# A change to a kernel

A Trainium2 kernel in Tile for eight cores. Each change is traced through the code before it is run; then its result is given, and at the end why.

## The inputs

From the reference program:

~~~python
D_MODEL = 1024
BATCH = 1
SEQ = 512
DEPTH = 1
GM_WIDTH = D_MODEL // 2
GM_GROUPS = 8
GM_CHUNK = 128
DIL_PAIRS = ((128, 1), (512, 4), (2048, 16))
N_DIL = len(DIL_PAIRS)
HEADS_PER_GROUP = 8
HEAD_DIM = 64
ATT_WIDTH = HEADS_PER_GROUP * HEAD_DIM
N_ATT_HEADS = N_DIL * HEADS_PER_GROUP
ATT_BLOCK = 128
NEG_INF = -1e30
REL_BUCKETS = 32
REL_MAX_EXACT = 16
REL_MAX_DIST = 2048
N_EXPERTS = 32
TOP_K = 4
D_EXPERT = D_MODEL
SWIGLU_LIMIT = 7.0
SWIGLU_ALPHA = 1.702
MOE_BLOCK = 128
DN_ALPHA = (2 * DEPTH) ** 0.25
DN_BETA = (8 * DEPTH) ** -0.25
LN_EPS = 1e-5
UV_COLS = 2 * GM_WIDTH
QKV_COLS = N_DIL * 3 * ATT_WIDTH
GATE_COLS = 2 * D_MODEL
IN_COLS = UV_COLS + QKV_COLS + GATE_COLS
kernel_name = "hybrid_gmlp_dilated_attn_moe_deepnorm"
_first_inputs = setup_float32
_narrow_inputs = setup_float32
~~~

The reference program's inputs, by name, type and shape, before any split over the cores:

~~~text
x: bfloat16 [1, 512, 1024]
c: bfloat16 [1, 1024]
w_ada: bfloat16 [1, 1024, 6144]
b_ada: bfloat16 [1, 6144]
w_in: bfloat16 [1, 1024, 7680]
gm_ln_g: bfloat16 [1, 512]
gm_ln_b: bfloat16 [1, 512]
gm_w_s: bfloat16 [1, 8, 128, 128]
gm_b_s: bfloat16 [1, 8, 128]
w_branch_a: bfloat16 [1, 512, 1024]
w_branch_b: bfloat16 [1, 512, 1024]
w_out: bfloat16 [1, 1024, 1024]
rel_bias: bfloat16 [32, 24]
ln1_g: bfloat16 [1, 1024]
ln1_b: bfloat16 [1, 1024]
w_router: bfloat16 [1, 1024, 32]
b_router: bfloat16 [1, 32]
w_gate: bfloat16 [1, 32, 1024, 1024]
b_gate: bfloat16 [1, 32, 1024]
w_up: bfloat16 [1, 32, 1024, 1024]
b_up: bfloat16 [1, 32, 1024]
w_down: bfloat16 [1, 32, 1024, 1024]
b_down: bfloat16 [1, 32, 1024]
ln2_g: bfloat16 [1, 1024]
ln2_b: bfloat16 [1, 1024]
~~~

## The kernel

This version passes the check below. Lines that stand in the diff are not repeated here, as marked.

~~~python
import math
import numpy as np
import ml_dtypes
import concourse.bass as bass
from concourse import mybir
BF = mybir.dt.bfloat16
F32 = mybir.dt.float32
AF = mybir.ActivationFunctionType
OP = mybir.AluOpType
AX = mybir.AxisListType
ALPHA = 2.0 ** 0.25
EPS = 1e-5
GROUPS = [list(range(8))]
ALL8 = ("core_a", "core_b", "hbm")
GRP = ("core_a", "core_b")
def input_shard_spec():
    return {
        "w_ada": (None, None, ALL8),
        "b_ada": (None, ALL8),
        "gm_ln_g": (None, ALL8),
        "gm_ln_b": (None, ALL8),
        "gm_w_s": (None, ALL8, None, None),
        "gm_b_s": (None, ALL8, None),
        "w_gate": (None, GRP, None, "hbm"),
        "w_up": (None, GRP, None, "hbm"),
        "w_down": (None, GRP, "hbm", None),
        "b_gate": (None, GRP, "hbm"),
        "b_up": (None, GRP, "hbm"),
    }
def _bucket(d):
    d = np.asarray(d)
    df = np.float32(d)
    large = 16 + (np.log(np.maximum(df, np.float32(16.0)) / np.float32(16.0)) / np.float32(math.log(128.0)) * np.float32(16.0))
    large = np.minimum(large.astype(np.int32), 31)
    return np.where(d < 16, d, large)
def _bias_onehots():
    def build(dist, valid):
        oh = np.zeros((33, len(dist)), np.float32)
        b = _bucket(np.maximum(dist, 0))
        for i in range(len(dist)):
            if valid[i]:
                oh[b[i], i] = 1.0
            else:
                oh[32, i] = 1.0
        return oh
    d0 = 511 - np.arange(1023)
    v0 = build(d0, (d0 >= 0) & (d0 <= 128))
    d1 = 127 - np.arange(255)
    v1 = build(d1 * 4, d1 >= 0)
    v2 = build(d1 * 4, (d1 >= 0) & (d1 % 4 == 0))
    pad = np.zeros((33, 1), np.float32)
    return np.concatenate([v0, pad, v1, pad, v2, pad], axis=1)
def kernel(tc, ins, outs):
    nc = tc.nc
    PE, DVE, ACT, POOL, SP = nc.tensor, nc.vector, nc.scalar, nc.gpsimd, nc.sync
    pid = nc.partition_id()
    eye = np.eye(128, dtype=np.float32)
    tril = np.tril(np.ones((128, 128), np.float32))
    cst = np.concatenate([eye, tril.T, np.ones((128, 128), np.float32), eye[::-1]], axis=1).astype(ml_dtypes.bfloat16)
    c_bf = nc.inline_tensor(cst, name="cst_bf")
    pair = np.zeros((128, 128), np.float32)
    for a in range(128):
        pair[a, a] = 0.5
        pair[a, a ^ 64] = 0.5
    c_f32 = nc.inline_tensor(np.concatenate([eye, pair], axis=1), name="cst_f32")
    c_oh = nc.inline_tensor(_bias_onehots().astype(ml_dtypes.bfloat16), name="cst_oh")
    vec_d = nc.dram_tensor("vec_d", [1536], BF)
    mod_d = nc.dram_tensor("mod_d", [48, 128], BF)
    w_d = nc.dram_tensor("w_d", [512, 32], F32)
# ... lines 70 to 84 stand in the diff
        SP.dma_start(out=c_row[:], in_=ins["c"][0].rearrange("(k p) -> k p", p=128))
        ACT.dma_start(out=cb[:], in_=c_bf[:, :])
        cf = pool.tile([128, 256], F32, name="cf")
        ACT.dma_start(out=cf[:], in_=c_f32[:, :])
# ... lines 89 to 101 stand in the diff
            src = w_in[0, k * 128:k * 128 + 128, 0:5632].rearrange("p (j c) -> p j c", c=512)[:, :, bass.ds(pid * 64, 64)]
            SP.dma_start(out=win[:, k, :, :], in_=src)
        for k in range(8):
            src = w_in[0, k * 128:k * 128 + 128, 5632:7680].rearrange("p (j c) -> p j c", c=1024)[:, :, bass.ds(pid * 128, 128)]
            SP.dma_start(out=wga[:, k, :, :], in_=src)
        tab = p1.tile([33, 3], BF, name="tab")
        DVE.memset(tab[32:33, :], -1e30)
        POOL.dma_start(out=tab[0:32, :], in_=ins["rel_bias"].rearrange("b (g h) -> b g h", h=8)[:, :, bass.ds(pid, 1)].rearrange("b g h -> b (g h)"), allow_slow_non_contiguous=True)
        oh = p1.tile([33, 1536], BF, name="oh")
        ACT.dma_start(out=oh[:], in_=c_oh[:, :])
        ws_n = p1.tile([128, 128], BF, name="ws_n")
        ACT.dma_start(out=ws_n[:], in_=ins["gm_w_s"][0, 0])
        bs_row = p1.tile([1, 128], BF, name="bs_row")
        ACT.dma_start(out=bs_row[:], in_=ins["gm_b_s"][0])
        gmg = p1.tile([128, 64], BF, name="gmg")
# ... lines 117 to 127 stand in the diff
                SP.dma_start(out=xo[h * 64 + t * 16:h * 64 + t * 16 + 16, :], in_=ins["x"][0, bass.ds(pid * 16 + t * 128, 16), h * 512:h * 512 + 512])
        lnv = pool.tile([128, 4, 512], BF, name="lnv")
        for i, nm in enumerate(("ln1_g", "ln1_b", "ln2_g", "ln2_b")):
            for h in range(2):
                SP.dma_start(out=lnv[h * 64:h * 64 + 64, i, :], in_=ins[nm][0, h * 512:h * 512 + 512].partition_broadcast(64))
        wrt = p1.tile([128, 8, 32], BF, name="wrt")
        SP.dma_start(out=wrt[:], in_=ins["w_router"][0].rearrange("(k p) e -> p k e", p=128))
        brt = p1.tile([1, 32], BF, name="brt")
        SP.dma_start(out=brt[:], in_=ins["b_router"][:, :])
        bdn = pool.tile([32, 1024], BF, name="bdn")
        SP.dma_start(out=bdn[:], in_=ins["b_down"][0])
        bgu_r = pool.tile([64, 128], BF, name="bgu_r")
        SP.dma_start(out=bgu_r[0:32, :], in_=ins["b_gate"][0].rearrange("e (m p) -> (e m) p", p=128))
        SP.dma_start(out=bgu_r[32:64, :], in_=ins["b_up"][0].rearrange("e (m p) -> (e m) p", p=128))
        cps = ps.tile([128, 8], BF, name="cps", tag="m0")
        PE.transpose(cps[:], c_row[:], ident[0:8, 0:8])
        cth = p1.tile([128, 8], F32, name="cth")
        csl = p1.tile([128, 8], BF, name="csl")
        ACT.activation(cth[:], cps[:], AF.Tanh, scale=0.5)
        DVE.scalar_tensor_tensor(cth[:], cth[:], 1.0, cps[:], OP.add, OP.mult)
        DVE.tensor_scalar(csl[:], cth[:], 0.5, None, OP.mult)
        mps = ps.tile([128, 6], F32, name="mps", tag="m1")
        PE.matmul(mps[:], lhsT=b_row[:], rhs=ident[0:6, 0:6], start=True, stop=False, skip_group_check=True)
        for k in range(8):
            for j in range(6):
                PE.matmul(mps[:, j:j + 1], lhsT=wada[:, k, j * 128:j * 128 + 128], rhs=csl[:, k:k + 1], start=False, stop=(k == 7 and j == 5), skip_group_check=True)
        mine = p1.tile([128, 6], F32, name="mine")
        DVE.tensor_copy(mine[:], mps[:])
        modT = pool.tile([128, 8, 6], F32, name="modT")
        with tc.collective(replica_groups=GROUPS, shared_outs=[modT[:]], sems=1) as cc:
            (s,) = cc.sems
            cc.remote_dma_broadcast_einops(modT[:], mine[:], remote_sem=s, repeat="R p f -> S p R f")
            cc.wait_inc(s, 16, acquire=[modT[:]])
        mt = modT[:].rearrange("p r f -> p (r f)")
        sc1 = p1.tile([128, 8], F32, name="sc1")
        DVE.tensor_scalar(sc1[:], mt[:, 8:16], 1.0, None, OP.add)
        mrp = ps.tile([48, 128], F32, name="mrp", tag="m0")
        PE.matmul(mrp[:], lhsT=mt, rhs=identf, start=True, stop=True)
        mrow = p1.tile([48, 128], BF, name="mrow")
        DVE.tensor_copy(mrow[:], mrp[:])
        SP.dma_start(out=mod_d[:, :], in_=mrow[:])
        modv = pool.tile([128, 4, 512], BF, name="modv")
# ... lines 170 to 175 stand in the diff
            PE.matmul(vp[:, 0:n], lhsT=tab[:, g:g + 1], rhs=oh[:, o:o + n], start=True, stop=True)
            DVE.tensor_copy(vrow[:, o:o + n], vp[:, 0:n])
        SP.dma_start(out=vec_d[:].unsqueeze(0), in_=vrow[:])
        B0 = p1.tile([128, 4, 512], BF, name="B0")
        B12 = p1.tile([128, 2, 128], BF, name="B12")
        va = vec_d[:]
# ... lines 182 to 188 stand in the diff
                DVE.bn_stats(stt[:, h, :], x[:, t, h * 512:h * 512 + 512])
            mv = p1.tile([128, 2], F32, name="mv", tag="mv", bufs=2)
# ... lines 191 to 201 stand in the diff
            else:
                ACT.activation(hT[:, k, :], src, AF.Identity, bias=mt[:, k:k + 1], scale=sc1[:, k:k + 1])
        def perm(ap):
            return ap.rearrange("p (l r) -> p r l", r=4)
        vgp = ps.tile([128, 4, 64], F32, name="vgp", tag="mm", bufs=2)
        for t in range(4):
            for k in range(8):
                PE.matmul(vgp[:, t, :], lhsT=hT[:, k, t * 128:t * 128 + 128], rhs=win[:, k, 1, :], start=(k == 0), stop=(k == 7))
        vg = p1.tile([128, 4, 64], F32, name="vg")
        ACT.activation(vg[:], vgp[:], AF.Gelu_apprx_tanh)
        vst = p1.tile([128, 4, 2], F32, name="vst")
        for t in range(4):
            st6 = p1.tile([128, 6], F32, name="st6", tag="st6", bufs=2)
            DVE.bn_stats(st6[:], vg[:, t, :])
            DVE.bn_aggr(vst[:, t, :], st6[:])
        vsa = p1.tile([128, 8, 8], F32, name="vsa")
        with tc.collective(replica_groups=GROUPS, shared_outs=[vsa[:]], sems=1) as cc:
            (s,) = cc.sems
            cc.remote_dma_broadcast_einops(vsa[:], vst[:].rearrange("p a b -> p (a b)"), remote_sem=s, repeat="R p f -> S p R f")
            cc.wait_inc(s, 16, acquire=[vsa[:]])
        up = ps.tile([64, 512], F32, name="up", tag="mm", bufs=2)
        for k in range(8):
            PE.matmul(up[:], lhsT=win[:, k, 0, :], rhs=hT[:, k, :], start=(k == 0), stop=(k == 7))
        uT = p1.tile([64, 512], BF, name="uT")
        ACT.activation(uT[:], up[:], AF.Gelu_apprx_tanh)
        gsend = p1.tile([128, 2, 512], BF, name="gsend")
        for a in range(2):
# ... lines 229 to 235 stand in the diff
        with tc.collective(replica_groups=GROUPS, shared_outs=[grecv[:]], sems=1) as cc:
# ... lines 237 to 244 stand in the diff
                PE.matmul(qp[:], lhsT=win[:, k, 2 + 3 * g:4 + 3 * g, :].rearrange("p a b -> p (a b)"), rhs=hT[:, k, :], start=(k == 0), stop=(k == 7))
            ACT.activation(qT[:, g, :].rearrange("p (r l) -> p r l", r=4), perm(qp[0:64, :]), AF.Copy, scale=0.125)
            if g == 0:
                DVE.tensor_copy(kT[:, g, :], qp[64:128, :])
            else:
                DVE.tensor_copy(kT[:, g, :].rearrange("p (r l) -> p r l", r=4), perm(qp[64:128, :]))
        V = p1.tile([128, 3, 4, 64], BF, name="V")
        for g in range(3):
            vp_ = ps.tile([128, 4, 64], F32, name="vp_", tag="mm", bufs=2)
            for t in range(4):
                for k in range(8):
# ... lines 256 to 264 stand in the diff
            for g in (1, 2):
                PE.matmul(S[:, 384 + 128 * g:512 + 128 * g], lhsT=qT[:, g, r * 128:r * 128 + 128], rhs=kT[:, g, r * 128:r * 128 + 128], start=False, stop=True, skip_group_check=True)
            nm = p1.tile([128, 1], F32, name="nm", tag="nm", bufs=2)
            DVE.reduce_max(nm[:], S[:, 0:768], axis=AX.X, negate=True)
            P = p1.tile([128, 6, 128], BF, name="P", tag="P", bufs=2)
            den = p1.tile([128, 1], F32, name="den", tag="den", bufs=2)
            ACT.activation(P[:].rearrange("p a b -> p (a b)"), S[:, 0:768], AF.Exp, bias=nm[:], accum_out=den[:])
            rd = p1.tile([128, 1], F32, name="rd", tag="rd", bufs=2)
            DVE.reciprocal(rd[:], den[:])
            PTp = ps.tile([128, 6, 128], BF, name="PTp", tag="tp", bufs=2)
            for j in range(6):
                PE.transpose(PTp[:, j, :], P[:, j, :], ident)
            PT = p1.tile([128, 6, 128], BF, name="PT", tag="PT", bufs=2)
            DVE.tensor_copy(PT[:, 0:3], PTp[:, 0:3])
            ACT.copy(PT[:, 3:6], PTp[:, 3:6])
            Op = ps.tile([128, 64], F32, name="Op", tag="m1")
            for j in range(6):
                rhs = V[:, 0, j, :] if j < 4 else V[:, j - 3, r, :]
                PE.matmul(Op[:], lhsT=PT[:, j, :], rhs=rhs, start=(j == 0), stop=(j == 5))
            Os = p1.tile([128, 64], BF, name="Os", tag="Os", bufs=2)
            DVE.tensor_scalar(Os[:], Op[:], rd[:], None, OP.mult)
            OTp = ps.tile([64, 128], BF, name="OTp", tag="m0")
            PE.transpose(OTp[:], Os[:], ident)
            ACT.copy(ysend[64:128].rearrange("p s (t q r) -> p t s q r", t=4, r=4)[:, :, :, :, r], OTp[:].rearrange("p (t s q) -> p t s q", t=4, s=8))
        mu = p1.tile([128, 8], F32, name="mu")
        sq = p1.tile([128, 8, 4], F32, name="sq")
        vs4 = vsa[:].rearrange("p r (t b) -> p r t b", b=2)
        DVE.tensor_tensor(sq[:], vs4[:, :, :, 0], vs4[:, :, :, 0], OP.mult)
        DVE.tensor_tensor(sq[:], sq[:], vs4[:, :, :, 1], OP.add)
        ex2 = p1.tile([128, 4], F32, name="ex2")
        DVE.reduce_sum(mu[:, 0:4], vs4[:, :, :, 0].rearrange("p r t -> p t r"), axis=AX.X)
        DVE.reduce_sum(ex2[:], sq[:].rearrange("p r t -> p t r"), axis=AX.X)
        DVE.tensor_scalar(mu[:, 0:4], mu[:, 0:4], 0.125, None, OP.mult)
        DVE.tensor_tensor(mu[:, 4:8], mu[:, 0:4], mu[:, 0:4], OP.mult)
        DVE.scalar_tensor_tensor(ex2[:], ex2[:], 0.125, mu[:, 4:8], OP.mult, OP.subtract)
        rstd(ex2[:], ex2[:])
        vn = p1.tile([128, 4, 64], F32, name="vn")
        vln = p1.tile([128, 4, 64], BF, name="vln")
        for t in range(4):
            DVE.tensor_scalar(vn[:, t, :], vg[:, t, :], mu[:, t:t + 1], ex2[:, t:t + 1], OP.subtract, OP.mult)
        DVE.tensor_tensor(vn[:], vn[:], gmg[:].unsqueeze(1).broadcast_to([128, 4, 64]), OP.mult)
        DVE.tensor_tensor(vln[:], vn[:], gmb[:].unsqueeze(1).broadcast_to([128, 4, 64]), OP.add)
        wsp = ps.tile([128, 128], BF, name="wsp", tag="m0")
        PE.transpose(wsp[:], ws_n[:], ident)
        wsT = p1.tile([128, 128], BF, name="wsT")
        DVE.tensor_tensor(wsT[:], wsp[:], triu, OP.mult)
        sp_ = ps.tile([64, 4, 128], F32, name="sp_", tag="mm", bufs=2)
        for t in range(4):
            PE.matmul(sp_[:, t, :], lhsT=ones[0:1, 0:64], rhs=bs_row[:], start=True, stop=False)
            PE.matmul(sp_[:, t, :], lhsT=vln[:, t, :], rhs=wsT[:], start=False, stop=True)
        DVE.tensor_tensor(ysend[0:64].rearrange("p s (t q) -> p t s q", t=4), sp_[:].rearrange("p t (s q) -> p t s q", s=8), uT[:].rearrange("p (t s q) -> p t s q", t=4, s=8), OP.mult)
        yrecv = p1.tile([128, 8, 64], BF, name="yrecv")
        with tc.collective(replica_groups=GROUPS, shared_outs=[yrecv[:]], sems=1) as cc:
            (s,) = cc.sems
            cc.remote_dma_broadcast_einops(yrecv[:], ysend[:], remote_sem=s, rearrange="R p S c -> S p R c")
            cc.wait_inc(s, 16, acquire=[yrecv[:]])
        Ap = ps.tile([128, 8, 64], F32, name="Ap", tag="mm", bufs=2)
        Bp = ps.tile([128, 8, 64], F32, name="Bp", tag="mm", bufs=2)
        for ct in range(8):
# ... lines 324 to 331 stand in the diff
        DVE.tensor_tensor(mT[:], m1[:], m2[:], OP.add)
        mix = ps.tile([128, 512], F32, name="mix", tag="mm", bufs=2)
        for ct in range(8):
            for h in range(2):
                PE.matmul(mix[h * 64:h * 64 + 64, :], lhsT=mT[:, ct, :], rhs=wout[:, ct, h * 512:h * 512 + 512], start=(ct == 0), stop=(ct == 7))
        def ln_stats(z, tagp):
            s6 = pool.tile([128, 6], F32, name="s6" + tagp)
            DVE.bn_stats(s6[:], z)
            a = pool.tile([128, 4], F32, name="a" + tagp)
            DVE.bn_aggr(a[:, 0:2], s6[:])
            DVE.tensor_tensor(a[:, 2:3], a[:, 0:1], a[:, 0:1], OP.mult)
            DVE.tensor_tensor(a[:, 3:4], a[:, 1:2], a[:, 2:3], OP.add)
            pp = ps.tile([128, 4], F32, name="pp" + tagp, tag="m1")
            PE.matmul(pp[:], lhsT=pairf, rhs=a[:], start=True, stop=True)
            b = pool.tile([128, 4], F32, name="b" + tagp)
            DVE.tensor_copy(b[:], pp[:])
            DVE.tensor_tensor(b[:, 1:2], b[:, 0:1], b[:, 0:1], OP.mult)
# ... lines 349 to 355 stand in the diff
        mu1, rs1 = ln_stats(z[:], "1")
        DVE.tensor_scalar(x1[:], z[:], mu1, rs1, OP.subtract, OP.mult)
        DVE.tensor_tensor(x1[:], x1[:], lnv[:, 0, :], OP.mult)
        DVE.tensor_tensor(x1[:], x1[:], lnv[:, 1, :], OP.add)
        mu2, rs2 = ln_stats(x1[:], "2")
        h2 = pool.tile([128, 512], BF, name="h2")
        DVE.tensor_scalar(z[:], x1[:], mu2, rs2, OP.subtract, OP.mult)
        DVE.scalar_tensor_tensor(z[:], modv[:, 2, :], 1.0, z[:], OP.add, OP.mult)
        DVE.tensor_tensor(h2[:], z[:], modv[:, 1, :], OP.add)
        h2p = ps.tile([128, 4, 128], BF, name="h2p", tag="tp", bufs=2)
        for j in range(4):
            PE.transpose(h2p[:, j, :], h2[:, j * 128:j * 128 + 128], ident)
        h2T = pool.tile([128, 4, 128], BF, name="h2T")
        DVE.tensor_copy(h2T[:], h2p[:])
        lg = ps.tile([64, 32], F32, name="lg", tag="m0")
        PE.matmul(lg[:], lhsT=ones[0:1, 0:64], rhs=brt[:], start=True, stop=False)
        for h in range(2):
            for j in range(4):
                PE.matmul(lg[:], lhsT=h2T[:, j, h * 64:h * 64 + 64], rhs=wrt[:, h * 4 + j, :], start=False, stop=(h == 1 and j == 3))
        ls = pool.tile([64, 32], F32, name="ls")
        DVE.tensor_copy(ls[:], lg[:])
        t8 = pool.tile([64, 8], F32, name="t8")
        DVE.max(t8[:], ls[:])
        ng = pool.tile([64, 1], F32, name="ng")
        DVE.tensor_scalar(ng[:], t8[:, 0:1], -1.0, None, OP.mult)
        ex = pool.tile([64, 32], F32, name="ex")
        ACT.activation(ex[:], ls[:], AF.Exp, bias=ng[:])
        em = pool.tile([64, 32], F32, name="em")
        sm = pool.tile([64, 1], F32, name="sm")
        DVE.scalar_tensor_tensor(em[:], ls[:], t8[:, 3:4], ex[:], OP.is_ge, OP.mult, accum_out=sm[:])
        DVE.reciprocal(sm[:], sm[:])
        wt = pool.tile([64, 32], F32, name="wt")
        DVE.tensor_scalar(wt[:], em[:], sm[:], None, OP.mult)
        wbf = pool.tile([64, 32], BF, name="wbf")
        DVE.tensor_copy(wbf[:], wt[:])
        wTp = ps.tile([32, 64], BF, name="wTp", tag="m0")
        PE.transpose(wTp[:], wbf[:], ident[0:64, 0:64])
        wT = pool.tile([32, 64], BF, name="wT")
        DVE.tensor_copy(wT[:], wTp[:])
# ... lines 395 to 421 stand in the diff
            wd = wpool.tile([128, 4, 1024], BF, name="wd", tag="wd")
# ... lines 423 to 476 stand in the diff
            for h in range(2):
                n += cc.remote_dma_broadcast_einops(oa[:, :, h * 512:h * 512 + 512], yo[h * 64:h * 64 + 64], remote_sem=s, repeat="R (t q) f -> S (R q) t f", sizes={"q": 16, "t": 4})
            cc.wait_inc(s, n, acquire=[oa[:]])
        SP.dma_start(out=outs[0][0].rearrange("(t p) d -> p t d", p=128), in_=oa[:])
~~~

## The check

Each version is built for the chip and then run in the instruction-level simulator with its race detector on. The run must end, and the outputs must be finite and agree with the reference within bounds. A version can fail by a data race, a semaphore race, a deadlock, NaN or inf, wrong values, a read of memory that it has not written, or a refusal by the build. The simulator fills memory that was never written with NaN and refuses most reads of bytes that still belong to an earlier tile. Tile gives a tile its slot at its first write; tiles of one tag take their slots in the order in which the code first writes them, while other ready work may be reordered; a deadlock over slots is found when the kernel is built. The race detector takes semaphore waits and drains, with what follows from them, as order. Queue order serves between TensorE's matmuls and transposes, except in the row-tile case below; on another engine it does not order a compute instruction's write after an earlier compute instruction's read, whatever the distance. It also counts as data races, when nothing orders them, two engines on one PSUM bank and 32-partition quadrant, reads included; two matmuls from different row tiles of one tiling mode into one bank and quadrant; and two Pool instructions in which different Q7 cores both read or both write the same 16 partitions, the cores being counted from each operand's start partition. A wait on an engine's compute instruction covers its earlier compute instructions. Most reads of SBUF or PSUM bytes last written under another tensor's name are refused, padding included.

## Change 1, to the kernel above

~~~diff
--- before.py
+++ after.py
@@ -70,15 +70,21 @@
     import contextlib
     with contextlib.ExitStack() as st:
         pool = st.enter_context(tc.sbuf_pool(name="main", bufs=1))
-        wpool = st.enter_context(tc.sbuf_pool(name="wexp", bufs=2))
+        wps = contextlib.ExitStack()
+        wpool = wps.enter_context(tc.sbuf_pool(name="wexp", bufs=4, side="right"))
         p1s = contextlib.ExitStack()
         p1 = p1s.enter_context(tc.sbuf_pool(name="p1", bufs=1))
         ps = st.enter_context(tc.psum_pool(name="ps", bufs=1))
+        psa = p1s.enter_context(tc.psum_pool(name="psa", bufs=1))
         mhalf = pool.tile([128, 4], F32, name="mhalf")
         POOL.memset(mhalf[:], -0.5)
         def rstd(out, var):
             DVE.tensor_scalar(out, var, EPS, None, OP.add)
             POOL.tensor_tensor(out, out, mhalf[:, 0:out.shape[1]], OP.pow)
+        io1 = pool.tile([128, 512], F32, name="io1")
+        POOL.iota(io1[:], [[1, 512]], base=1, channel_multiplier=0, allow_small_or_imprecise_dtypes=True)
+        iop = pool.tile([128, 8], F32, name="iop")
+        POOL.iota(iop[:], [[0, 8]], base=0, channel_multiplier=1, allow_small_or_imprecise_dtypes=True)
         cb = pool.tile([128, 512], BF, name="cb")
         ident, triu, ones, flip = cb[:, 0:128], cb[:, 128:256], cb[:, 256:384], cb[:, 384:512]
         c_row = p1.tile([8, 128], BF, name="c_row")
@@ -89,13 +95,13 @@
         identf, pairf = cf[:, 0:128], cf[:, 128:256]
         b_row = p1.tile([6, 128], BF, name="b_row")
         SP.dma_start(out=b_row[:], in_=ins["b_ada"][0].rearrange("(k p) -> k p", p=128))
-        wada = p1.tile([128, 8, 768], BF, name="wada")
+        wada = p1.tile([128, 8, 768], BF, name="wada", tag="big1")
         for kk in range(2):
             SP.dma_start(out=wada[:, kk * 4:kk * 4 + 4, :], in_=ins["w_ada"][0, kk * 512:kk * 512 + 512, :].rearrange("(k p) c -> p k c", p=128))
-        x = p1.tile([128, 4, 1024], BF, name="x")
+        x = p1.tile([128, 4, 1024], BF, name="x", tag="xq")
         for t in range(4):
             ACT.dma_start(out=x[:, t, :], in_=ins["x"][0, t * 128:t * 128 + 128, :])
-        win = p1.tile([128, 8, 11, 64], BF, name="win")
+        win = p1.tile([128, 8, 11, 64], BF, name="win", tag="big2")
         wga = p1.tile([128, 8, 2, 128], BF, name="wga")
         w_in = ins["w_in"]
         for k in range(8):
@@ -117,11 +123,6 @@
         gmb = p1.tile([128, 64], BF, name="gmb")
         ACT.dma_start(out=gmg[:], in_=ins["gm_ln_g"][0].partition_broadcast(128))
         ACT.dma_start(out=gmb[:], in_=ins["gm_ln_b"][0].partition_broadcast(128))
-        wbr = p1.tile([128, 8, 1024], BF, name="wbr")
-        SP.dma_start(out=wbr[0:64], in_=ins["w_branch_a"][0].rearrange("(r p) d -> p r d", p=64))
-        SP.dma_start(out=wbr[64:128], in_=ins["w_branch_b"][0].rearrange("(r p) d -> p r d", p=64))
-        wout = p1.tile([128, 8, 1024], BF, name="wout")
-        SP.dma_start(out=wout[:], in_=ins["w_out"][0].rearrange("(r p) d -> p r d", p=128))
         xo = p1.tile([128, 512], BF, name="xo")
         for h in range(2):
             for t in range(4):
@@ -170,6 +171,9 @@
         md = mod_d[:, :].rearrange("a b -> (a b)").rearrange("(v h f) -> h v f", h=2, f=512)
         for h in range(2):
             SP.dma_start(out=modv[h * 64:h * 64 + 64], in_=md[h, 2:6, :].partition_broadcast(64))
+        wbr = p1.tile([128, 8, 1024], BF, name="wbr", tag="big1")
+        SP.dma_start(out=wbr[0:64], in_=ins["w_branch_a"][0].rearrange("(r p) d -> p r d", p=64))
+        SP.dma_start(out=wbr[64:128], in_=ins["w_branch_b"][0].rearrange("(r p) d -> p r d", p=64))
         vrow = p1.tile([1, 1536], BF, name="vrow")
         for (g, o, n) in ((0, 0, 512), (0, 512, 512), (1, 1024, 256), (2, 1280, 256)):
             vp = ps.tile([1, 512], F32, name="vp", tag="m1")
@@ -182,7 +186,6 @@
         SP.dma_start(out=B0[:], in_=bass.AP(tensor=va.tensor, offset=3, ap=[[4, 128], [-1, 4], [1, 512]]))
         SP.dma_start(out=B12[:], in_=bass.AP(tensor=va.tensor, offset=1024, ap=[[1, 128], [256, 2], [1, 128]]))
         hT = p1.tile([128, 8, 512], BF, name="hT")
-        xn = p1.tile([128, 4, 1024], BF, name="xn")
         for t in range(4):
             stt = p1.tile([128, 2, 6], F32, name="stt", tag="stt", bufs=2)
             for h in range(2):
@@ -191,11 +194,11 @@
             DVE.bn_aggr(mv[:], stt[:].rearrange("p a b -> p (a b)"))
             rs = p1.tile([128, 1], F32, name="rs", tag="rs", bufs=2)
             rstd(rs[:], mv[:, 1:2])
-            DVE.tensor_scalar(xn[:, t, :], x[:, t, :], mv[:, 0:1], rs[:], OP.subtract, OP.mult)
+            DVE.tensor_scalar(x[:, t, :], x[:, t, :], mv[:, 0:1], rs[:], OP.subtract, OP.mult)
         for k in range(8):
             tp = ps.tile([128, 4, 128], BF, name="tp", tag="tp", bufs=2)
             for t in range(4):
-                PE.transpose(tp[:, t, :], xn[:, t, k * 128:k * 128 + 128], ident)
+                PE.transpose(tp[:, t, :], x[:, t, k * 128:k * 128 + 128], ident)
             src = tp[:].rearrange("p a b -> p (a b)")
             if k % 2 == 0:
                 DVE.tensor_scalar(hT[:, k, :], src, sc1[:, k:k + 1], mt[:, k:k + 1], OP.mult, OP.add)
@@ -229,7 +232,7 @@
             gp = ps.tile([128, 512], F32, name="gp", tag="mm", bufs=2)
             for k in range(8):
                 PE.matmul(gp[:], lhsT=wga[:, k, a, :], rhs=hT[:, k, :], start=(k == 0), stop=(k == 7))
-            gth = p1.tile([128, 512], F32, name="gth", tag="gth", bufs=2)
+            gth = p1.tile([128, 512], F32, name="gth", tag="f2", bufs=2)
             ACT.activation(gth[:], gp[:], AF.Tanh, scale=0.5)
             DVE.tensor_scalar(gsend[:, a, :].rearrange("p (s t q) -> p t s q", s=8, t=4), gth[:].rearrange("p (t s q) -> p t s q", t=4, s=8), 0.5, 0.5, OP.mult, OP.add)
         grecv = p1.tile([128, 8, 2, 64], BF, name="grecv")
@@ -237,8 +240,8 @@
             (s,) = cc.sems
             cc.remote_dma_broadcast_einops(grecv[:], gsend[:], remote_sem=s, rearrange="R p a (S c) -> S p R a c")
             cc.wait_inc(s, 16, acquire=[grecv[:]])
-        qT = p1.tile([64, 3, 512], BF, name="qT")
-        kT = p1.tile([64, 3, 512], BF, name="kT")
+        qk = p1.tile([64, 6, 512], BF, name="qk", tag="xq")
+        qT, kT = qk[:, 0:3, :], qk[:, 3:6, :]
         for g in range(3):
             qp = ps.tile([128, 512], F32, name="qp", tag="mm", bufs=2)
             for k in range(8):
@@ -256,9 +259,11 @@
                     lt = hT[:, k, t * 128:t * 128 + 128] if g == 0 else perm(hT[:, k, :])[:, t, :]
                     PE.matmul(vp_[:, t, :], lhsT=lt, rhs=win[:, k, 4 + 3 * g, :], start=(k == 0), stop=(k == 7))
             DVE.tensor_copy(V[:, g], vp_[:])
+        wout = p1.tile([128, 8, 1024], BF, name="wout", tag="big2")
+        SP.dma_start(out=wout[:], in_=ins["w_out"][0].rearrange("(r p) d -> p r d", p=128))
         ysend = p1.tile([128, 8, 64], BF, name="ysend")
         for r in range(4):
-            S = ps.tile([128, 1024], F32, name="S", tag="S")
+            S = psa.tile([128, 1024], F32, name="S", tag="S2")
             PE.matmul(S[:, 0:512], lhsT=flip, rhs=B0[:, r, :], start=True, stop=False)
             PE.matmul(S[:, 0:512], lhsT=qT[:, 0, r * 128:r * 128 + 128], rhs=kT[:, 0, :], start=False, stop=True)
             PE.matmul(S[:, 512:768], lhsT=flip, rhs=B12[:].rearrange("p a b -> p (a b)"), start=True, stop=False, skip_group_check=True)
@@ -324,8 +329,8 @@
             for R in range(8):
                 PE.matmul(Ap[:, ct, :], lhsT=wbr[0:64, R, ct * 128:ct * 128 + 128], rhs=yrecv[0:64, R, :], start=(R == 0), stop=(R == 7))
                 PE.matmul(Bp[:, ct, :], lhsT=wbr[64:128, R, ct * 128:ct * 128 + 128], rhs=yrecv[64:128, R, :], start=(R == 0), stop=(R == 7))
-        m1 = p1.tile([128, 8, 64], F32, name="m1_")
-        m2 = p1.tile([128, 8, 64], F32, name="m2_")
+        m1 = p1.tile([128, 8, 64], F32, name="m1_", tag="f2", bufs=2)
+        m2 = p1.tile([128, 8, 64], F32, name="m2_", tag="f2", bufs=2)
         mT = p1.tile([128, 8, 64], BF, name="mT")
         DVE.tensor_tensor(m1[:], Ap[:], grecv[:, :, 0, :], OP.mult)
         DVE.tensor_tensor(m2[:], Bp[:], grecv[:, :, 1, :], OP.mult)
@@ -349,7 +354,7 @@
             DVE.tensor_tensor(b[:, 2:3], b[:, 3:4], b[:, 1:2], OP.subtract)
             rstd(b[:, 2:3], b[:, 2:3])
             return b[:, 0:1], b[:, 2:3]
-        z = pool.tile([128, 512], F32, name="z")
+        z = p1.tile([128, 512], F32, name="z")
         x1 = pool.tile([128, 512], F32, name="x1")
         DVE.tensor_tensor(z[:], mix[:], modv[:, 0, :], OP.mult)
         DVE.scalar_tensor_tensor(z[:], xo[:], ALPHA, z[:], OP.mult, OP.add)
@@ -395,27 +400,80 @@
         bdp = ps.tile([128, 512], F32, name="bdp", tag="mm", bufs=2)
         for h in range(2):
             PE.matmul(bdp[h * 64:h * 64 + 64, :], lhsT=wT[:], rhs=bdn[:, h * 512:h * 512 + 512], start=True, stop=True)
-        bds = pool.tile([128, 512], F32, name="bds")
+        bds = pool.tile([128, 512], BF, name="bds")
         ACT.copy(bds[:], bdp[:])
         p1s.close()
+        psb = st.enter_context(tc.psum_pool(name="psb", bufs=2))
         p2 = st.enter_context(tc.sbuf_pool(name="p2", bufs=1))
-        h2a = p2.tile([128, 8, 8, 64], BF, name="h2a")
+        I32 = mybir.dt.int32
+        h2a = p2.tile([128, 4, 1024], BF, name="h2a")
         wdr = p2.tile([128, 4, 32], F32, name="wdr")
-        with tc.collective(replica_groups=GROUPS, shared_outs=[h2a[:], wdr[:]], sems=1) as cc:
-            (s,) = cc.sems
+        with tc.collective(replica_groups=GROUPS, shared_outs=[h2a[:], wdr[:]], sems=2) as cc:
+            s, s2 = cc.sems
+            n2 = cc.remote_dma_broadcast_einops(wdr[:], wt[:], remote_sem=s2, repeat="R (t q) e -> S (R q) t e", sizes={"t": 4, "q": 16})
             n = 0
             for h in range(2):
-                n += cc.remote_dma_broadcast_einops(h2a[:, h * 4:h * 4 + 4], h2T[:, :, h * 64:h * 64 + 64], remote_sem=s, repeat="R p j c -> S p j R c")
-            n += cc.remote_dma_broadcast_einops(wdr[:], wt[:], remote_sem=s, repeat="R (t q) e -> S (R q) t e", sizes={"t": 4, "q": 16})
-            cc.wait_inc(s, n, acquire=[h2a[:], wdr[:]])
+                n += cc.remote_dma_broadcast_einops(h2a[:, :, h * 512:h * 512 + 512], h2[h * 64:h * 64 + 64], remote_sem=s, repeat="R (t q) f -> S (R q) t f", sizes={"t": 4, "q": 16})
+            cc.wait_inc(s2, n2, acquire=[wdr[:]])
+            cc.wait_inc(s, n, acquire=[h2a[:]])
         bgp = ps.tile([128, 64], BF, name="bgp", tag="m0")
         PE.transpose(bgp[:], bgu_r[:], ident[0:64, 0:64])
         bgu = p2.tile([128, 64], F32, name="bgu")
         DVE.tensor_copy(bgu[:], bgp[:])
-        bu1 = p2.tile([128, 32], F32, name="bu1")
+        YL = 2560
         wown = p2.tile([128, 4, 8], F32, name="wown")
         DVE.tensor_copy(wown[:], wdr[:, :, bass.ds((pid // 2) * 8, 8)])
-        acc = p2.tile([128, 4, 1024], F32, name="acc")
+        mk = p2.tile([128, 4, 8], BF, name="mk")
+        DVE.tensor_scalar(mk[:], wown[:], 0.0, None, OP.is_gt)
+        inf = p2.tile([128, 224], BF, name="inf")
+        POOL.memset(inf[:], 0.0)
+        infv = inf[:, 0:96].rearrange("p (t e c) -> p t e c", t=4, e=8)
+        DVE.tensor_copy(infv[:, :, :, 0], iop[:].unsqueeze(1).broadcast_to([128, 4, 8]))
+        for t in range(4):
+            POOL.memset(infv[:, t, :, 1], float(t))
+        DVE.tensor_scalar(infv[:, :, :, 2], wown[:], 1.0 / 1.702, None, OP.mult)
+        cum = ps.tile([128, 4, 8], F32, name="cum", tag="m0")
+        for t in range(4):
+            for t2 in range(t):
+                PE.matmul(cum[:, t, :], lhsT=ones, rhs=mk[:, t2, :], start=(t2 == 0), stop=False)
+            PE.matmul(cum[:, t, :], lhsT=triu, rhs=mk[:, t, :], start=(t == 0), stop=True)
+        cnt = ps.tile([128, 8], F32, name="cnt", tag="m1")
+        for t in range(4):
+            PE.matmul(cnt[:], lhsT=ones, rhs=mk[:, t, :], start=(t == 0), stop=(t == 3))
+        sl1 = p2.tile([128, 4, 8], F32, name="sl1")
+        DVE.tensor_tensor(sl1[:], cum[:], mk[:], OP.mult)
+        cn = p2.tile([1, 8], F32, name="cn")
+        DVE.tensor_copy(cn[:], cnt[0:1, :])
+        onr = p2.tile([1, 8], F32, name="onr")
+        POOL.memset(onr[:], 1.0)
+        cs = p2.tile([1, 8], F32, name="cs")
+        DVE.tensor_tensor_scan(cs[:], onr[:], cn[:], 0.0, OP.mult, OP.add)
+        ri = p2.tile([1, 32], I32, name="ri")
+        DVE.tensor_scalar(ri[:, 0:8], cn[:], 1.0, None, OP.max)
+        DVE.tensor_tensor(ri[:, 8:16], cs[:], cn[:], OP.subtract)
+        DVE.tensor_copy(ri[:, 16:17], cs[:, 7:8])
+        ET = mybir.EngineType
+        shr = {}
+        offs = {}
+        for e in range(8):
+            for eng, et in ((PE, ET.PE), (DVE, ET.DVE), (ACT, ET.Activation)):
+                v = nc.values_load(ri[0:1, e:e + 1], engines=[et], min_val=1, max_val=512, skip_runtime_bounds_check_because="counts of 512 tokens")
+                sr = eng.shape_register(e)
+                eng.move_shape([sr], [[(1, v)]])
+                shr[et, e] = sr
+            for et in (ET.DVE, ET.Activation):
+                offs[et, e] = nc.values_load(ri[0:1, 8 + e:9 + e], engines=[et], min_val=0, max_val=2048, skip_runtime_bounds_check_because="sum of counts")
+        tot = nc.values_load(ri[0:1, 16:17], engines=[ET.DVE], min_val=0, max_val=2048, skip_runtime_bounds_check_because="sum of counts")
+        YT = p2.tile([128, 8, YL], BF, name="YT")
+        POOL.memset(YT[:], 0.0)
+        rowp = p2.tile([3, YL], BF, name="rowp")
+        POOL.memset(rowp[:], 0.0)
+        ubuf = [p2.tile([128, 512], BF, name="ub%d" % i) for i in range(2)]
+        sbuf_ = [p2.tile([128, 512], BF, name="sb%d" % i) for i in range(2)]
+        for b_ in ubuf + sbuf_:
+            POOL.memset(b_[:], 0.0)
+        def dyn(ap, et, e):
+            return ap.shape_from_register(shr[et, e])
         for e in range(8):
             wg = wpool.tile([128, 8, 512], BF, name="wg", tag="wg")
             wu = wpool.tile([128, 8, 512], BF, name="wu", tag="wu")
@@ -423,54 +481,100 @@
             SP.dma_start(out=wg[:], in_=ins["w_gate"][0, e].rearrange("(k p) f -> p k f", p=128))
             SP.dma_start(out=wu[:], in_=ins["w_up"][0, e].rearrange("(k p) f -> p k f", p=128))
             SP.dma_start(out=wd[:], in_=ins["w_down"][0, e].rearrange("(k p) f -> p k f", p=128))
-            aT = p2.tile([128, 4, 4, 8, 16], BF, name="aT", tag="aT", bufs=2)
+            P = p2.tile([128, 4, 512], BF, name="P2", tag="P2")
+            for t in range(4):
+                DVE.tensor_scalar(dyn(P[:, t, :], ET.DVE, e), dyn(io1[:], ET.DVE, e), sl1[:, t, e:e + 1], None, OP.is_equal)
+            XT = p2.tile([128, 8, 512], BF, name="XT", tag="XT", bufs=2)
+            for k in range(8):
+                xp = ps.tile([128, 512], F32, name="xp", tag="tp", bufs=2)
+                for t in range(4):
+                    PE.matmul(dyn(xp[:], ET.PE, e), lhsT=h2a[:, t, k * 128:k * 128 + 128], rhs=dyn(P[:, t, :], ET.PE, e), start=(t == 0), stop=(t == 3))
+                if k % 2 == 0:
+                    DVE.tensor_copy(dyn(XT[:, k, :], ET.DVE, e), dyn(xp[:], ET.DVE, e))
+                else:
+                    ACT.activation(dyn(XT[:, k, :], ET.Activation, e), dyn(xp[:], ET.Activation, e), AF.Copy)
+            rp = ps.tile([128, 512], F32, name="rp", tag="m1")
+            for t in range(4):
+                PE.matmul(dyn(rp[:], ET.PE, e), lhsT=inf[:, (t * 8 + e) * 3:(t * 8 + e) * 3 + 128], rhs=dyn(P[:, t, :], ET.PE, e), start=(t == 0), stop=(t == 3))
+            DVE.tensor_copy(rowp[:, bass.ds(offs[ET.DVE, e], 512)], rp[0:3, :])
+            aT = p2.tile([128, 4, 512], BF, name="aT", tag="aT")
             for m in range(4):
                 gp = ps.tile([128, 512], F32, name="gp2", tag="mm", bufs=2)
                 for k in range(8):
-                    PE.matmul(gp[:], lhsT=wg[:, k, m * 128:m * 128 + 128], rhs=h2a[:, k].rearrange("p r c -> p (r c)"), start=(k == 0), stop=(k == 7))
+                    PE.matmul(dyn(gp[:], ET.PE, e), lhsT=wg[:, k, m * 128:m * 128 + 128], rhs=dyn(XT[:, k, :], ET.PE, e), start=(k == 0), stop=(k == 7))
                 up2 = ps.tile([128, 512], F32, name="up2", tag="mm", bufs=2)
                 for k in range(8):
-                    PE.matmul(up2[:], lhsT=wu[:, k, m * 128:m * 128 + 128], rhs=h2a[:, k].rearrange("p r c -> p (r c)"), start=(k == 0), stop=(k == 7))
-                gs = p2.tile([128, 512], F32, name="gs", tag="gs", bufs=2)
-                DVE.tensor_scalar(gs[:], gp[:], bgu[:, e * 4 + m:e * 4 + m + 1], 7.0, OP.add, OP.min)
-                sg = p2.tile([128, 512], F32, name="sg", tag="sg", bufs=2)
-                ACT.activation(sg[:], gs[:], AF.Silu, scale=1.702)
-                us = p2.tile([128, 512], F32, name="us", tag="us", bufs=2)
-                DVE.tensor_scalar(us[:], up2[:], bgu[:, 32 + e * 4 + m:33 + e * 4 + m], 7.0, OP.add, OP.min)
-                DVE.tensor_scalar(us[:], us[:], -7.0, 1.0, OP.max, OP.add)
-                DVE.scalar_tensor_tensor(aT[:, m].rearrange("p t r q -> p r t q"), us[:].rearrange("p (r t q) -> p r t q", r=8, t=4), 1.0 / 1.702, sg[:].rearrange("p (r t q) -> p r t q", r=8, t=4), OP.mult, OP.mult) if False else None
-                DVE.tensor_tensor(us[:], us[:], sg[:], OP.mult)
-                ACT.activation(aT[:, m].rearrange("p t r q -> p r t q"), us[:].rearrange("p (r t q) -> p r t q", r=8, t=4), AF.Copy, scale=1.0 / 1.702)
-            for t in range(4):
-                for h in range(2):
-                    yp = ps.tile([128, 512], F32, name="yp", tag="S")
-                    for m in range(4):
-                        PE.matmul(yp[:], lhsT=aT[:, m, t].rearrange("p r q -> p (r q)"), rhs=wd[:, m, h * 512:h * 512 + 512], start=(m == 0), stop=(m == 3))
-                    dst = acc[:, t, h * 512:h * 512 + 512]
-                    if e == 0:
-                        DVE.tensor_scalar(dst, yp[:], wown[:, t, e:e + 1], None, OP.mult)
-                    else:
-                        DVE.scalar_tensor_tensor(dst, yp[:], wown[:, t, e:e + 1], dst, OP.mult, OP.add)
-        accb = p2.tile([128, 4, 1024], BF, name="accb")
-        DVE.tensor_copy(accb[:], acc[:])
-        prt = p2.tile([128, 8, 512], BF, name="prt")
+                    PE.matmul(dyn(up2[:], ET.PE, e), lhsT=wu[:, k, m * 128:m * 128 + 128], rhs=dyn(XT[:, k, :], ET.PE, e), start=(k == 0), stop=(k == 7))
+                gs = p2.tile([128, 512], F32, name="gs", tag="gs", bufs=3)
+                us = p2.tile([128, 512], F32, name="us", tag="gs", bufs=3)
+                ub, sb = ubuf[m % 2], sbuf_[m % 2]
+                DVE.tensor_scalar(dyn(gs[:], ET.DVE, e), dyn(gp[:], ET.DVE, e), bgu[:, e * 4 + m:e * 4 + m + 1], 7.0, OP.add, OP.min)
+                ACT.activation(dyn(sb[:], ET.Activation, e), dyn(gs[:], ET.Activation, e), AF.Silu, scale=1.702)
+                DVE.tensor_scalar(dyn(us[:], ET.DVE, e), dyn(up2[:], ET.DVE, e), bgu[:, 32 + e * 4 + m:33 + e * 4 + m], 7.0, OP.add, OP.min)
+                DVE.tensor_scalar(dyn(ub[:], ET.DVE, e), dyn(us[:], ET.DVE, e), -7.0, 1.0, OP.max, OP.add)
+                POOL.tensor_tensor(aT[:, m, :], ub[:], sb[:], OP.mult)
+            for k in range(8):
+                yp = psb.tile([128, 512], F32, name="yp", tag="S", bufs=2)
+                for m in range(4):
+                    PE.matmul(dyn(yp[:], ET.PE, e), lhsT=wd[:, m, k * 128:k * 128 + 128], rhs=dyn(aT[:, m, :], ET.PE, e), start=(m == 0), stop=(m == 3))
+                if k % 2 == 0:
+                    DVE.tensor_copy(YT[:, k, bass.ds(offs[ET.DVE, e], 512)], yp[:])
+                else:
+                    ACT.copy(YT[:, k, bass.ds(offs[ET.Activation, e], 512)], yp[:])
+        DVE.memset(YT[:, :, bass.ds(tot, 512)], 0.0)
+        DVE.memset(rowp[:, bass.ds(tot, 512)], 0.0)
+        wps.close()
+        p3 = st.enter_context(tc.sbuf_pool(name="p3", bufs=1))
+        cols = p3.tile([128, 16, 3], F32, name="cols")
+        cp = ps.tile([128, 16, 3], F32, name="cp", tag="m0")
+        for b in range(16):
+            PE.matmul(cp[:, b, :], lhsT=rowp[:, b * 128:b * 128 + 128], rhs=ident[0:3, 0:3], start=True, stop=True)
+        DVE.tensor_copy(cols[:], cp[:])
+        tok = p3.tile([128, 16], F32, name="tok")
+        DVE.scalar_tensor_tensor(tok[:], cols[:, :, 1], 128.0, cols[:, :, 0], OP.mult, OP.add)
+        DVE.tensor_scalar(tok[:], tok[:], 1.0, None, OP.add)
+        y = p3.tile([128, 16, 1024], BF, name="y")
+        PT2 = p3.tile([128, 16, 512], BF, name="PT2")
+        for b in range(16):
+            DVE.tensor_scalar(PT2[:, b, :], io1[:], tok[:, b:b + 1], cols[:, b, 2:3], OP.is_equal, OP.mult)
+            for hh in range(2):
+                tp2 = ps.tile([128, 512], F32, name="tp2", tag="mm", bufs=2)
+                for k in range(4):
+                    PE.matmul(tp2[:, k * 128:k * 128 + 128], lhsT=YT[:, hh * 4 + k, b * 128:b * 128 + 128], rhs=ident, start=True, stop=True)
+                if hh == 0:
+                    DVE.tensor_copy(y[:, b, 0:512], tp2[:])
+                else:
+                    ACT.copy(y[:, b, 512:1024], tp2[:])
+        accb = p3.tile([128, 4, 1024], BF, name="accb")
+        for t in range(4):
+            for h in range(2):
+                op = psb.tile([128, 512], F32, name="op", tag="S", bufs=2)
+                for b in range(16):
+                    PE.matmul(op[:], lhsT=PT2[:, b, t * 128:t * 128 + 128], rhs=y[:, b, h * 512:h * 512 + 512], start=(b == 0), stop=(b == 15))
+                if h == 0:
+                    DVE.tensor_copy(accb[:, t, 0:512], op[:])
+                else:
+                    ACT.copy(accb[:, t, 512:1024], op[:])
+        prt = p3.tile([128, 8, 512], BF, name="prt")
         with tc.collective(replica_groups=GROUPS, shared_outs=[prt[:]], sems=1) as cc:
             (s,) = cc.sems
             n = 0
             for h in range(2):
                 n += cc.remote_dma_broadcast_einops(prt[h * 64:h * 64 + 64], accb[:, :, h * 512:h * 512 + 512], remote_sem=s, rearrange="R (S q) t f -> S (t q) R f", sizes={"q": 16})
             cc.wait_inc(s, n, acquire=[prt[:]])
-        ff = p2.tile([128, 512], F32, name="ff")
-        DVE.reduce_sum(ff[:], prt[:].rearrange("p r f -> p f r"), axis=AX.X)
-        DVE.tensor_tensor(ff[:], ff[:], bds[:], OP.add)
+        ffp = ps.tile([128, 512], F32, name="ffp", tag="mm", bufs=2)
+        for R in range(8):
+            PE.matmul(ffp[:], lhsT=ident, rhs=prt[:, R, :], start=(R == 0), stop=(R == 7))
+        ff = p3.tile([128, 512], F32, name="ff")
+        DVE.tensor_tensor(ff[:], ffp[:], bds[:], OP.add)
         DVE.tensor_tensor(ff[:], ff[:], modv[:, 3, :], OP.mult)
         DVE.scalar_tensor_tensor(ff[:], x1[:], ALPHA, ff[:], OP.mult, OP.add)
         mu3, rs3 = ln_stats(ff[:], "3")
         DVE.tensor_scalar(ff[:], ff[:], mu3, rs3, OP.subtract, OP.mult)
         DVE.tensor_tensor(ff[:], ff[:], lnv[:, 2, :], OP.mult)
-        yo = p2.tile([128, 512], BF, name="yo")
+        yo = p3.tile([128, 512], BF, name="yo")
         DVE.tensor_tensor(yo[:], ff[:], lnv[:, 3, :], OP.add)
-        oa = p2.tile([128, 4, 1024], BF, name="oa")
+        oa = p3.tile([128, 4, 1024], BF, name="oa")
         with tc.collective(replica_groups=GROUPS, shared_outs=[oa[:]], sems=1) as cc:
             (s,) = cc.sems
             n = 0
~~~

### Trace

1. The diff in order.
 - Pools: `wexp` goes to `bufs=4, side="right"`; new `psa`; new `io1`, `iop`.
 - Tags: `wada`/`wbr` share `big1`, `x`/`qk` share `xq`, `win`/`wout` share `big2`, `gth`/`m1`/`m2` share `f2`. `xn` is dropped and LN is done in place.
 - `S` moves to `psa` under `S2`; `z` moves to `p1`; `bds` becomes BF.
 - After `p1s.close()`: pool `psb`; two-semaphore collective into `h2a`, `wdr`.
 - Routing: `mk`, `inf`, `cum` (m0), `cnt` (m1), `sl1`, `cn`, `cs`, `ri`, shape registers and offsets.
 - Expert loop: `P2`, `XT`, `rp` (m1), `aT`, `gs`, `ub`/`sb`, `yp` (tag S of `psb`), `YT`, `rowp`, many operands through `dyn`.
 - Tail: memsets at `tot`, `p3`, `cols`, `y`, `PT2`, `accb`, `prt`, `ffp`.

2. Is there SBUF room while `main`, `wexp` and `p1` are all open?
 - `main`, with 32-byte padding: io1 2048, cb+cf 2048, lnv 4096, bdn 2048, modv 4096, x1 2048, h2+h2T 2048, bds 1024 and small ones about 1600, near 21056.
 - `wexp`: 3 × 8192 × 4 = 98304.
 - `p1`: big1 16384, xq 8192, big2 16384, wga 4096, oh 3072, hT 8192, vrow 3072, B0 4096, f2 4096, P and PT 6144, gsend+grecv 4096, z 2048 and the rest, about 93376.
 - The total is 212736 against about 208 KiB, of which about 212,800 are usable. It fits by about 100 bytes on the printed names, so it is tight but not refused on this sum.

3. Room later?
 - `p2`: YT 40960, XT 16384, h2a 8192, gs 6144, rowp 5120, four buffers 4096, P2 4096, aT 4096 and small ones, about 90.8 thousand bytes. That is under the about 93,500 left.
 - `p3` opens after `wps.close()` frees 98304. y 32768 + PT2 16384 + accb, prt, oa 24576 + small fit.

4. PSUM banks: `ps` has m0, m1, mm ×2 and tp ×2 = 6. `psa` holds [128,1024] F32 = 2 banks, total 8. After the close `psb` takes 2. This fits.

5. Could the shared tags deadlock or overwrite?
 - `wbr` is first written after the `wada` matmuls in code order, and its loads depend on nothing later than them.
 - `wout` follows the last `win` reader, the V loop. `qk` follows the transposes of `x`.
 - `f2` has two slots: gth, gth, m1, m2, each earlier reader being upstream. No cycle appears.

6. In-place `x`: `DVE.tensor_scalar(x[:, t, :], x[:, t, :], ...)` comes after `bn_stats` on the same t, and the transposes read it later. Input and output coincide exactly element for element. This closes.

7. Routing.
 - `inf[:, (t * 8 + e) * 3:... + 128]`: the largest start is 93, end 221, inside 224, and all of `inf` is memset first.
 - `cum` for t=0 uses triu alone; t=3 adds three `ones` terms, so it is an inclusive rank from 1. `sl1` is rank or 0 and is compared with `io1` from 1 up, which matches.
 - The groups in `cum` run one after another on disjoint columns of one bank. The Trainium skill's PSUM page says a `first_mm` clears bits and not data, so finished columns keep their sums.
 - `ri[:, 8:16]` is the exclusive offset and `tot` the full sum.

8. Stale tails in SBUF.
 - For a typical count n ≈ 64 (512·4/32), `dyn` writes only n columns of `P`, `XT`, `gs`, `us`, `ub`, `sb`.
 - `POOL.tensor_tensor(aT[:, m, :], ub[:], sb[:], OP.mult)` reads all 512. The line `POOL.memset(b_[:], 0.0)` over `ubuf + sbuf_` wrote those bytes under the same names, so this full read is covered.
 - The matmuls on `XT`, `P` and `aT` use `dyn` for the same n.

9. Does the same hold for PSUM? First trip, e=0, n ≈ 64: `PE.matmul(dyn(rp[:], ET.PE, e), ... rhs=dyn(P[:, t, :], ET.PE, e), ...)` writes columns 0..63 of `rp`. Next is `DVE.tensor_copy(rowp[:, bass.ds(offs[ET.DVE, e], 512)], rp[0:3, :])`, which reads all 512 columns on partitions 0 to 2.
 - Who wrote columns 64..511 of the m1 slot? On partition 0 it was `vp` [1,512], through `vp[:, 0:n]` with n=512. Later tenants `Op` (64 columns), `pp1`, `pp2` (4) and `cnt` (8) reach no further.
 - On partitions 1 and 2 no printed line writes past column 63.
 - No memset of `rp` is printed. The bytes are another tile's on partition 0 and never written on partitions 1 and 2.

10. Would the values be harmless? The excess columns land in `rowp` beyond offset+n. The next expert overwrites them, and `DVE.memset(rowp[:, bass.ds(tot, 512)], 0.0)` clears the last tail. The result would be sound arithmetically, but the check refuses the read itself when bytes were last written under another tensor's name. The later overwriting does not undo that.

11. The same pattern occurs in `yp`.
 - `PE.matmul(dyn(yp[:], ET.PE, e), ...)` writes n columns, then `DVE.tensor_copy(YT[:, k, ...], yp[:])` or `ACT.copy` reads 512.
 - The two `psb` banks can be those `S` held in `psa`, of which columns 0..767 were written as `S` and 768..1023 never.
 - Middle trip e=3: the slot's columns past the largest earlier count are still unwritten by `yp`. In the last trip likewise.

12. Remaining places.
 - The tail memset ends at tot+512 ≤ 2560 = YL, so no out-of-bounds access.
 - `cp` reads 16 blocks of 128 = 2048 columns of the zeroed `rowp`. `tp2` and `op` are fully written.
 - `ffp` sums eight blocks by identity.
 - Two semaphores `s`, `s2` each count one group of writes.
 - The pow stays in `rstd`. POOL touches no PSUM.

13. Weighing: space is tight but adds up, and the tags close. The read of `rp[0:3, :]` after an n-column write is met in the first expert for any count below 512, likely ahead of the `yp` reads. The forecast is a refused read of bytes that the tile never wrote. The residual doubts are the margin of about 100 bytes, which would be a build refusal, and NaN reported first.

Verdict before the run: it reads memory that it has not written, or goes out of bounds (chance of passing: 14 in 100).

### Result

The version read memory that it had not written, or went out of bounds.

~~~text
concourse.bass_interp.WorkerFailure: Worker process crashed during simulation: 1 (exit code 1), 2 (exit code 1), 3 (exit code 1), 4 (exit code 1), 5 (exit code 1), 6 (exit code 1), 7 (exit code 1), 8 (exit code 1)
Worker 1 raised RuntimeError: Attempt to read data for psum tensor rp_1352 (id: 64) accessed memory that's potentially conflicting with
- vp_278 (line 179, id: 5)
- vp_284 (line 179, id: 7)
- Op_739 (line 285, id: 40)
~~~

## Trying a fix

Step 9 found this fault. The refused tensor is rp_1352 (id 64); vp_278 and vp_284 (line 179, ids 5 and 7) and Op_739 (line 285, id 40) are the earlier m1 tenants. Full writes must precede the wide reads, for yp of step 11 too.

~~~diff
--- before.py
+++ after.py
@@ -495,4 +495,5 @@
                     ACT.activation(dyn(XT[:, k, :], ET.Activation, e), dyn(xp[:], ET.Activation, e), AF.Copy)
             rp = ps.tile([128, 512], F32, name="rp", tag="m1")
+            DVE.memset(rp[:], 0.0)
             for t in range(4):
                 PE.matmul(dyn(rp[:], ET.PE, e), lhsT=inf[:, (t * 8 + e) * 3:(t * 8 + e) * 3 + 128], rhs=dyn(P[:, t, :], ET.PE, e), start=(t == 0), stop=(t == 3))
@@ -516,4 +517,5 @@
             for k in range(8):
                 yp = psb.tile([128, 512], F32, name="yp", tag="S", bufs=2)
+                DVE.memset(yp[:], 0.0)
                 for m in range(4):
                     PE.matmul(dyn(yp[:], ET.PE, e), lhsT=wd[:, m, k * 128:k * 128 + 128], rhs=dyn(aT[:, m, :], ET.PE, e), start=(m == 0), stop=(m == 3))
~~~

Each memset owns all 512 columns before the matmuls overwrite the first n, so the full-width copies read finite bytes under their own name. Tile orders the memset before the TensorE writes in the same bank, and no space is added. The other register-shaped PSUM tiles are read at the same count. The remaining risk is a hidden fault in the dynamic offsets, the tail or the numeric bounds, since the run stopped at the first expert. Chance of passing: 80 in 100.

The patched version passed the check.

The patched version passed; it was not run on a chip. The patch removes the refused read: each `rp` and `yp` is written whole under its own name before it is read. It only quiets the check, since by the code the excess columns never reach the outputs, with or without it. The matmuls of each tile now wait for a `DVE.memset`. No version with only one of the two memsets was run. A full write is not the only way to meet the rule, as the text before the run has it: a read no longer than the matmuls' write would meet it too.

## Why change 1 failed

The deciding rule is the check's and the message's: most reads of bytes last written under another tensor's name are refused, and a slot's new tenant owns only what it has written.

Before the change `PE.matmul(yp[:], ...)` wrote all 512 columns of its tile ahead of the full read, and `rp` did not exist.

Only the checker objects: by the code, the next expert's copy overwrites the excess from offset+n, and `DVE.memset(rowp[:, bass.ds(tot, 512)], 0.0)` clears the last tail; `YT` is treated in the same way. It was not run on a chip.

The trace in hindsight. The forecast was right. Step 9 decided it, by setting n written columns against 512 read, with step 10 drawing the refusal. One detail in step 9 is false: for columns 64..511 it names `vp` "through `vp[:, 0:n]` with n=512". The last two `vp` tiles write n=256, so columns 64..255 were last written by the fourth and only 256..511 by an n=512 tile; the message naming two of them fits this. Step 9 also took n ≈ 64, at which `Op` would not be met; the message names `Op`, so n was likely smaller, and columns n to 63 were likely still `Op`'s on all three partitions.

The result settles two doubts of step 13: the build accepted the space, and no NaN came first. Step 11's whole read of `yp[:]` was not reached in the failing run; the patched version keeps that read but zeroes the tile first, so the run does not show whether it would have been refused.

To carry over. When a change gives a tile's writes a run-time length, check that every later read of that tile stays within the bytes that the tile has written by then, through a read of the same length or an earlier wider write. The slot's remaining bytes belong to earlier tiles that held them or were never written; a memset of other buffers does not cover them.
